# A change to a kernel

A Trainium2 kernel in Tile. Each change is traced through the code before it is run; then its result is given, and at the end why.

## The inputs

From the reference program:

~~~python
D_MODEL = 2048
BATCH = 1
SEQ = 256
DEPTH = 2
D_MIX = D_MODEL
GROUP_W = D_MIX // 4
LRU_W = GROUP_W
LRU_BLOCKS = 8
LRU_BLOCK_W = LRU_W // LRU_BLOCKS
LRU_CONV = 4
LRU_C = 8.0
ATT_HEADS = 8
ATT_KV_HEADS = 2
ATT_GROUP = ATT_HEADS // ATT_KV_HEADS
ATT_HEAD_DIM = GROUP_W // ATT_HEADS
ROPE_AXIS = ATT_HEAD_DIM // 2
ROPE_THETA = 10000.0
Q_BLOCK = 128
GRID_W = 64
HY_W = GROUP_W
HY_CONV = 3
HY_ORDER = 2
HY_BANDS = 8
HY_EMB = 2 * HY_BANDS + 1
HY_FFN = 64
HY_TARGET = 1e-2
HY_FAST_DECAY = 0.3
HY_SLOW_DECAY = 1.5
ML_HEADS = 4
ML_HEAD_DIM = GROUP_W // ML_HEADS
ML_CHUNK = 128
D_FF = -(-8 * D_MODEL // 768) * 256
EPS = 1e-6
IN_SIZES = (LRU_W, LRU_W, ATT_HEADS * ATT_HEAD_DIM, ATT_KV_HEADS * ATT_HEAD_DIM, ATT_KV_HEADS * ATT_HEAD_DIM, 3 * HY_W, GROUP_W, GROUP_W, GROUP_W, GROUP_W, 4 * ML_HEADS)
D_IN = sum(IN_SIZES)
kernel_name = 'hybrid_parallel_group_encoder'
~~~

The reference program's inputs, by name, type and shape:

~~~text
x: float32 [1, 256, 2048]
c: float32 [1, 2048]
w_in: float32 [2, 2048, 5392]
b_in: float32 [2, 5392]
w_out: float32 [2, 2048, 2048]
norm_mix_g: float32 [2, 2048]
norm_ffn_g: float32 [2, 2048]
ada_w: float32 [2, 2048, 12288]
ada_b: float32 [2, 12288]
lru_conv_w: float32 [2, 4, 512]
lru_conv_b: float32 [2, 512]
lru_wa: float32 [2, 2, 8, 64, 64]
lru_ba: float32 [2, 2, 512]
lru_wx: float32 [2, 2, 8, 64, 64]
lru_bx: float32 [2, 2, 512]
lru_lambda: float32 [2, 2, 512]
att_q_norm_g: float32 [2, 64]
att_k_norm_g: float32 [2, 64]
hy_conv_w: float32 [2, 3, 1536]
hy_conv_b: float32 [2, 1536]
hy_w1: float32 [2, 17, 64]
hy_b1: float32 [2, 64]
hy_w2: float32 [2, 64, 64]
hy_b2: float32 [2, 64]
hy_w3: float32 [2, 64, 2048]
hy_sin_freq: float32 [2, 64]
hy_decay: float32 [2, 2048]
hy_skip: float32 [2, 2, 512]
ml_norm_g: float32 [2, 512]
ffn_w1: float32 [2, 2048, 5632]
ffn_w3: float32 [2, 2048, 5632]
ffn_w2: float32 [2, 5632, 2048]
final_g: float32 [2048]
~~~

## The kernel

This version passes the check below. Parts that the changes do not touch are left out, as marked.

~~~python
import math
from contextlib import ExitStack
import numpy as np
import concourse.bacc as bacc
import concourse.bass as bass
import concourse.tile as tile
from concourse import mybir
from concourse.bass_utils import run_bass_kernel_spmd
F32 = mybir.dt.float32
F32R = mybir.dt.float32r
AF = mybir.ActivationFunctionType
ALU = mybir.AluOpType
AX = mybir.AxisListType
PSUM = bass.MemoryType.PSUM
P = 128
DEPTH = 2
D = 2048
T = 256
KT = D // P
DFF = 5632
FB = DFF // P
EPS = 1e-6
PARTS = ((0, 15), (15, 30), (30, 44))
BIG = 1e30
_W = dict(b_in=43, nmix=16, nffn=16, ada_b=96, lcw=16, lcb=4, lba=8, lbx=8, lam=8, qg=1, kg=1,
          hcw=36, hcb=12, skip=8, mlg=4, hb1=1, hb2=1, hsf=1, fin=16)
COL = {}
# ... lines 28 to 31 left out
NPAR = _o
_A_X, _A_G, _B_Q, _B_K, _B_V, _C_U, _D_Q, _D_K, _D_V, _D_O, _GATES = (
    0, 512, 1024, 1536, 1664, 1792, 3328, 3840, 4352, 4864, 5376)
def _in_columns():
    c = np.arange(P)
    blocks = []
    for half in range(2):
        for part in range(3):
            for i in range(2):
                blocks.append(_C_U + part * 512 + (half * 2 + i) * P + c)
    for base in (_D_Q, _D_K, _D_V):
        blocks += [base + i * P + c for i in range(4)]
    for i in range(4):
        blocks.append(np.concatenate([_B_Q + 64 * i + np.arange(64), _B_Q + 64 * (i + 4) + np.arange(64)]))
    blocks += [_B_K + c, _B_V + c]
    blocks += [_A_X + i * P + c for i in range(4)]
# ... lines 48 to 50 left out
IN_BLOCKS = _in_columns()
GATE_ROWS = np.concatenate([np.arange(4), 32 + np.arange(4), 64 + np.arange(4), 96 + np.arange(4)])
GATE_COLS = np.concatenate([_GATES + np.arange(4), _GATES + 8 + np.arange(4),
                            _GATES + 4 + np.arange(4), _GATES + 12 + np.arange(4)])
def _out_rows():
    r = [1024 + np.arange(1024)]
    for i in range(4):
        r += [512 + 64 * i + np.arange(64), 512 + 64 * (i + 4) + np.arange(64)]
    return np.concatenate(r + [np.arange(512)])
OUT_ROWS = _out_rows()
def _constants():
    f = np.float32
    c = {}
    c["ident"] = np.eye(P, dtype=f)
    misc = np.zeros((P, 16), f)
    misc[:, 0] = 1.0
# ... lines 67 to 84 left out
    col = np.tile(np.arange(64, dtype=f), T // 64)
# ... lines 86 to 114 left out
    fwd[:, T] = alt
    dft = np.zeros((P, 5, 512))
    for tt in range(2):
        dft[:, tt] = fwd[tt * P:(tt + 1) * P]
        dft[:, 2, tt * T:(tt + 1) * T] = var[tt * P:(tt + 1) * P].reshape(P, T)
    g = np.zeros((512, T))
    g[:T] = 2.0 * np.cos(w).T / 512.0
# ... lines 122 to 124 left out
    for i in range(2):
        dft[:, 3 + i, :T] = g[i * P:(i + 1) * P]
        dft[:, 3 + i, T:] = g[T + i * P:T + (i + 1) * P]
    c["dft"] = dft.astype(f)
    bands = np.linspace(1e-4, 7, 8, dtype=f)
    ang = (f(2.0 * math.pi) * pos / f(T))[:, None] * bands
# ... lines 131 to 133 left out
def _layout(i):
    a = {k: np.asarray(v) for k, v in i.items()}
    o = {}
    o["xT"] = a["x"][0].T.reshape(KT, P, T).transpose(1, 0, 2)
    o["c"] = a["c"]
    win = a["w_in"]
    sel = win[:, :, IN_BLOCKS.reshape(-1)].reshape(DEPTH, KT, P, 21, 256)
    o["w_in"] = sel.transpose(0, 3, 2, 1, 4)
    gate = np.zeros((DEPTH, D, P), win.dtype)
    gate[:, :, GATE_ROWS] = win[:, :, GATE_COLS]
    o["w_gate"] = gate.reshape(DEPTH, KT, P, P).transpose(0, 2, 1, 3)
    o["w_out"] = a["w_out"][:, OUT_ROWS].reshape(DEPTH, KT, P, 8, 256).transpose(0, 3, 2, 1, 4)
    w13 = np.stack([a["ffn_w1"], a["ffn_w3"]], axis=2).reshape(DEPTH, KT, P, 2, FB, P)
    o["w13"] = w13.transpose(0, 4, 2, 1, 3, 5).reshape(DEPTH, FB, P, KT, 256)
    o["w2"] = a["ffn_w2"].reshape(DEPTH, FB, P, 8, 256).transpose(0, 3, 2, 1, 4)
    o["ada"] = a["ada_w"].transpose(0, 2, 1).reshape(DEPTH, 96, P, D)
    def cols(v):
        return v.reshape(-1, P).T
    par = np.zeros((P, DEPTH, NPAR), np.float32)
    for l in range(DEPTH):
        def put(name, v):
            par[:v.shape[0], l, COL[name]:COL[name] + v.shape[1]] = v
# ... lines 156 to 158 left out
        put("b_in", b.T)
        put("nmix", cols(a["norm_mix_g"][l]))
        put("nffn", cols(a["norm_ffn_g"][l]))
        put("ada_b", cols(a["ada_b"][l]))
        put("lcw", cols(a["lru_conv_w"][l]))
        put("lcb", cols(a["lru_conv_b"][l]))
        put("lba", cols(a["lru_ba"][l]))
        put("lbx", cols(a["lru_bx"][l]))
        put("lam", cols(a["lru_lambda"][l]))
        put("qg", np.tile(a["att_q_norm_g"][l], 2)[:, None])
        put("kg", np.tile(a["att_k_norm_g"][l], 2)[:, None])
        put("hcw", cols(a["hy_conv_w"][l]))
        put("hcb", cols(a["hy_conv_b"][l]))
        put("skip", cols(a["hy_skip"][l]))
        put("mlg", cols(a["ml_norm_g"][l]))
        put("hb1", a["hy_b1"][l][:, None])
        put("hb2", a["hy_b2"][l][:, None])
        put("hsf", a["hy_sin_freq"][l][:, None])
        put("fin", cols(a["final_g"]))
    o["par"] = par
    lg = np.zeros((DEPTH, P, 2, 2, 4, P), np.float32)
    for k, name in enumerate(("lru_wa", "lru_wx")):
        w = a[name]
        for b in range(8):
            h = 64 * (b % 2)
            lg[:, h:h + 64, k, :, b // 2, h:h + 64] = w[:, :, b].transpose(0, 2, 1, 3)
    o["lru_w"] = lg.reshape(DEPTH, P, 16 * P)
    o["hy_w1"] = a["hy_w1"]
    o["hy_w2"] = a["hy_w2"]
    o["hy_w3"] = a["hy_w3"]
    o["hy_decay"] = a["hy_decay"]
    for k, v in _constants().items():
        o["k_" + k] = v
    return {k: np.ascontiguousarray(v) for k, v in o.items()}
LEAD, OUT_LEAD = 3, 5
class Lazy:
    def __init__(self, n, make):
        self.n, self.make, self.made = n, make, []
    def __len__(self):
        return self.n
    def __getitem__(self, k):
        while len(self.made) <= k:
            self.made.append(self.make(len(self.made)))
        return self.made[k]
class Net:
    NRAW, NHL, NADA = 5, 3, 2
    BUFS = dict(h=16, y=16, p=8, s=11, e=5)
    TAGS = dict(h="h", hw="h", dec="h", w3="h", pl="h",
                dft="y", spec="y", sl="y", yc="y", yd="y", yb="y", ya="y", g="y", lr="y", li="y", ad="p",
                p="p",
                he="s", hz="s", vt="s", hn="s", mask="s", gs="s", bs="s", ve="s", ht="s", hd="s",
                rope="s", perm="s", avt="s", aq="s", lw="s", xc="s", lh="s", lb="s",
                hsq="e", hs="e", ta="e", tb="e", me="e", pe="e", pt="e", lt="e")
    def __init__(self, ctx, tc, d):
        self.tc, self.nc, self.d = tc, tc.nc, d
        self.n = 0
        self.last = None
        e = ctx.enter_context
        self.cp = e(tc.tile_pool(name="cp", bufs=1))
        self.wp = e(tc.tile_pool(name="wp", bufs=self.NHL))
        self.sp = e(tc.tile_pool(name="sp", bufs=1))
        self.tp = e(tc.tile_pool(name="tp", bufs=5))
        self.yp = e(tc.tile_pool(name="yp", bufs=12))
        self.pa = e(tc.tile_pool(name="pa", bufs=3, space=PSUM))
        self.pm = e(tc.tile_pool(name="pm", bufs=5, space=PSUM))
        nc = self.nc
        self.par = self.cp.tile([P, DEPTH, NPAR], F32, name="par")
        nc.sync.dma_start(self.par, d["par"])
        self.ident = self.cp.tile([P, P], F32, name="ident")
        nc.sync.dma_start(self.ident, d["k_ident"])
        self.misc = self.cp.tile([P, 16], F32, name="misc")
        nc.sync.dma_start(self.misc, d["k_misc"])
        self.one = self.misc[:, 0:1]
    def nm(self, s):
        self.n += 1
        return f"{s}_{self.n}"
    def slot(self, s, dt=F32):
        tag = self.TAGS[s]
        return self.sp.tile([P, 512], dt, tag=tag, name=self.nm(s), bufs=self.BUFS[tag])
    def tmp(self, s, tag="tmp"):
        return self.tp.tile([P, T], F32, tag=tag, name=self.nm(s))
    def mtmp(self, s):
        return self.tmp(s, "mtmp")
    def tiny(self, n, s="v", tag="tiny"):
        t = self.yp.tile([P, 20], F32, tag=tag, name=self.nm(s))
        return t[:, :n]
    def bank(self, s="m"):
        return self.pm.tile([P, 512], F32, tag="m", name=self.nm(s))
    def pc(self, l, name, i=0, n=1):
        c = COL[name] + i
        return self.par[:, l, c:c + n]
    def load(self, dst, src):
        if self.last is None:
            self.nc.sync.dma_start(dst, src)
        else:
            with self.tc.issue_after(self.last):
                self.nc.sync.dma_start(dst, src)
    def weights(self, items):
        self.items = items
        self.n_dma = self.n_split = self.n_use = 0
        self.raw, self.hl = {}, {}
    def _load(self):
        ap, n = self.items[self.n_dma]
        t = self.wp.tile([P, 1024], F32, tag="raw", name=self.nm("raw"), bufs=self.NRAW)
        self.last = self.nc.sync.dma_start(t[:, :n], ap).ins
        self.raw[self.n_dma] = t
        self.n_dma += 1
    def _split(self):
        k = self.n_split
        n = self.items[k][1]
        t = self.raw.pop(k)
        with self.tc.high_priority(offset=1500):
            hi = self.wp.tile([P, 1024], F32R, tag="hi", name=self.nm("hi"))
            lo = self.wp.tile([P, 1024], F32R, tag="lo", name=self.nm("lo"))
            self.nc.scalar.activation(hi[:, :n], t[:, :n], AF.Copy)
            self.nc.vector.tensor_tensor(lo[:, :n], t[:, :n], hi[:, :n].bitcast(F32), ALU.subtract)
        self.hl[k] = (hi, lo)
        self.n_split += 1
    def next_weights(self):
        k = self.n_use
        while self.n_dma < min(len(self.items), k + self.NRAW):
            self._load()
        while self.n_split < min(len(self.items), k + self.NHL):
            self._split()
        self.n_use += 1
        return self.hl.pop(k)
    def abank(self):
        return self.pa.tile([P, 512], F32, tag="a", name=self.nm("a"))
    def product(self, banks, acts, m):
        mm = self.nc.tensor.matmul
        nk = len(acts)
        per = 8 // m
        for done in range(0, nk, per):
            use = [acts[done + i] for i in range(min(per, nk - done))]
            for ps in banks:
                hi, lo = self.next_weights()
                for i, a in enumerate(use):
                    for b in range(m):
                        o = ps[:, b * T:(b + 1) * T]
                        c = slice((i * m + b) * P, (i * m + b + 1) * P)
                        first = done + i == 0
                        last = done + i == nk - 1
                        mm(o, hi[:, c], a[:, :T], start=first and b == 0, stop=False, skip_group_check=True)
                        mm(o, hi[:, c], a[:, T:], start=False, stop=False, skip_group_check=True)
                        mm(o, lo[:, c], a[:, :T], start=False, stop=last, skip_group_check=True)
    def products(self, n, lead, acts):
        banks = [self.abank() if i < 3 else self.bank("a") for i in range(lead)]
        self.product(banks, acts, 2)
        yield from banks
        for _ in range(n - lead):
            ps = self.abank()
            self.product([ps], acts, 2)
            yield ps
    def split(self, dst, src):
        self.nc.scalar.activation(dst[:, :T], src, AF.Copy)
        self.nc.vector.tensor_tensor(dst[:, T:], src, dst[:, :T].bitcast(F32), ALU.subtract)
    def ada_init(self, order):
        nc = self.nc
        self.cb = self.cp.tile([P, D], F32, name="cb")
        nc.sync.dma_start(self.cb, self.d["c"].to_broadcast([P, D]))
        nc.scalar.activation(self.cb, self.cb, AF.Silu)
        self.mod = [self.cp.tile([P, 96], F32, name=f"mod{l}") for l in range(DEPTH)]
        self.acc = [self.cp.tile([P, 96, 2], F32, name=f"acc{l}") for l in range(DEPTH)]
        self.ada_items = [(l, b, h) for l, b in order for h in range(2)]
        self.ada_at = 0
        self.part = self.cp.tile([P, 32, 2], F32, name="part")
        self.ada_left = 0.0
    def ada(self, n, wide=False):
        nc = self.nc
        self.ada_left += n
        while self.ada_left >= 0.999 and self.ada_at < len(self.ada_items):
            self.ada_left -= 1
            l, b, h = self.ada_items[self.ada_at]
            self.ada_at += 1
            if wide and self.ada_at % 3:
                for q in range(2):
                    c = slice(h * 1024 + q * 512, h * 1024 + q * 512 + 512)
                    t = self.slot("ad")
                    self.load(t, self.d["ada"][l, b, :, c])
                    nc.vector.scalar_tensor_tensor(t, t, 1.0, self.cb[:, c], ALU.mult, ALU.mult,
                                                   accum_out=self.part[:, b, q:q + 1])
                nc.vector.tensor_tensor(self.acc[l][:, b, h:h + 1], self.part[:, b, 0:1], self.part[:, b, 1:2], ALU.add)
                if h == 1:
                    self.ada_sum(l, b)
                continue
            t = self.wp.tile([P, 1024], F32, tag="ada", name=self.nm("ada"), bufs=self.NADA)
            self.load(t, self.d["ada"][l, b, :, h * 1024:(h + 1) * 1024])
            nc.vector.scalar_tensor_tensor(t, t, 1.0, self.cb[:, h * 1024:(h + 1) * 1024], ALU.mult, ALU.mult,
                                           accum_out=self.acc[l][:, b, h:h + 1])
            if h == 1:
                self.ada_sum(l, b)
    def ada_sum(self, l, b):
        self.nc.vector.scalar_tensor_tensor(self.mod[l][:, b:b + 1], self.acc[l][:, b, 0:1], self.acc[l][:, b, 1:2],
                                            self.pc(l, "ada_b", b), ALU.add, ALU.add)
    def modc(self, l, j, k=0, n=1):
        return self.mod[l][:, j * 16 + k:j * 16 + k + n]
    def rsqrt(self, v, n):
        nc = self.nc
        r, a = self.tiny(n, "r"), self.tiny(n, "a")
        nc.scalar.activation(a, v, AF.Sqrt)
        nc.vector.reciprocal(r, a)
        b, c = self.tiny(n, "b"), self.tiny(n, "c")
        nc.vector.tensor_tensor(b, r, r, ALU.mult)
        nc.vector.scalar_tensor_tensor(b, b, -0.5, v, ALU.mult, ALU.mult)
        nc.vector.scalar_tensor_tensor(c, b, 1.5, r, ALU.add, ALU.mult)
        return c
    def square(self, k):
        nc = self.nc
        if k == 0:
            self.sq = self.cp.tile([P, T], F32, tag="sq", name=self.nm("sq"))
            nc.scalar.activation(self.sq, self.x[0], AF.Square)
            self.sqs = [self.sq]
            return
        t = self.tmp("sq")
        nc.scalar.activation(t, self.x[k], AF.Square)
        if k < KT - 2:
            nc.gpsimd.tensor_tensor(self.sq, self.sq, t, ALU.add)
        else:
            self.sqs.append(t)
    def rstd(self):
        nc = self.nc
        ps = self.bank("ss")
        for n, sq in enumerate(self.sqs):
            for tt in range(2):
                nc.tensor.matmul(ps[:, tt:tt + 1], sq[:, tt * P:(tt + 1) * P], self.one, start=n + tt == 0, stop=n == 2,
                                 skip_group_check=True)
        v, r = self.tiny(2), self.tiny(2)
        nc.vector.tensor_scalar(v, ps[:, :2], 1.0 / D, EPS, ALU.mult, ALU.add)
        nc.gpsimd.tensor_tensor(r, v, self.misc[:, 6:8], ALU.pow)
        pb = self.bank("rb")
        for tt in range(2):
            nc.tensor.transpose(pb[:, tt * P:(tt + 1) * P], r[:, tt:tt + 1].to_broadcast([P, P]), self.ident)
        return pb[:, :T]
    def norm(self, l, gname, jsh, jsc):
        nc = self.nc
        rb = self.rstd()
        def make(k):
            if self.first:
                self.ada(4, wide=True)
                self.first = k < KT - 1
            g = self.tiny(1, "g", "tinyn")
            nc.vector.scalar_tensor_tensor(g, self.modc(l, jsc, k), 1.0, self.pc(l, gname, k), ALU.add, ALU.mult)
            t = self.tmp("h")
            nc.vector.scalar_tensor_tensor(t, self.x[k], g, rb, ALU.mult, ALU.mult)
            h = self.slot("h", F32R)
            sh = self.modc(l, jsh, k)
            nc.scalar.activation(h[:, :T], t, AF.Identity, bias=sh)
            nc.vector.scalar_tensor_tensor(h[:, T:], t, sh, h[:, :T].bitcast(F32), ALU.add, ALU.subtract)
            return h
        return Lazy(KT, make)
    def dft(self):
        k = []
        for i in range(5):
            t = self.slot("dft")
            self.load(t, self.d["k_dft"][:, i])
            k.append(t)
        return k
    def sine(self, ps, b, sf):
        nc = self.nc
        z, n = self.mtmp("z"), self.mtmp("n")
        hi = float(np.float32(2 * math.pi))
        lo = float(2 * math.pi - np.float64(np.float32(2 * math.pi)))
        magic = 1.5 * 2.0 ** 23
        q = slice(0, 64)
        nc.vector.tensor_scalar(z[q], ps, b[q], sf[q], ALU.add, ALU.mult)
        nc.vector.tensor_scalar(n[q], z[q], 1.0 / (2 * math.pi), magic, ALU.mult, ALU.add)
        nc.vector.tensor_scalar(n[q], n[q], magic, None, ALU.subtract)
        nc.vector.scalar_tensor_tensor(z[q], n[q], -hi, z[q], ALU.mult, ALU.add)
        nc.vector.scalar_tensor_tensor(z[q], n[q], -lo, z[q], ALU.mult, ALU.add)
        nc.vector.tensor_scalar(z[q], z[q], 3.1415925, -3.1415925, ALU.min, ALU.max)
        h = self.mtmp("sin")
        nc.scalar.activation(h[q], z[q], AF.Sin)
        return h
    def spectra(self):
        nc, d = self.nc, self.d
        ft = self.mtmp("feat")
        nc.sync.dma_start(ft[:17, :], d["k_feat"])
        w, dc, w3 = [], [], {}
        for l in range(DEPTH):
            w.append(self.slot("hw"))
            nc.sync.dma_start(w[l][:17, 0:64], d["hy_w1"][l])
            nc.sync.dma_start(w[l][:64, 64:128], d["hy_w2"][l])
        for l in range(DEPTH):
            dc.append(self.slot("dec"))
            nc.sync.dma_start(dc[l][:4, :], d["hy_decay"][l].rearrange("(q c) -> q c", q=4))
            nc.scalar.activation(dc[l][:4, :], dc[l][:4, :], AF.Abs)
            for q in range(4):
                w3[l, q] = self.slot("w3")
                nc.sync.dma_start(w3[l, q][:64, :], d["hy_w3"][l, :, q * 512:(q + 1) * 512])
        dft = self.dft()
        h = [ft[:17, :]] * DEPTH
        for c, n, b in ((0, 17, "hb1"), (64, 64, "hb2")):
            for l in range(DEPTH):
                ps = self.bank()
                nc.tensor.matmul(ps[:64, :T], w[l][:n, c:c + 64], h[l], start=True, stop=True)
                h[l] = self.sine(ps[:64, :T], self.pc(l, b), self.pc(l, "hsf"))[:64, :]
        self.kept = nc.dram_tensor("spectra", (DEPTH, 2, 2, 3, P, 512), F32, kind="Internal").ap()
        self.rs = [[None, None] for _ in range(DEPTH)]
        for l in range(DEPTH):
            both = [self.spectrum(l, o, dft, h[l], w3, dc[l]) for o in range(2)]
            while both:
                both = [g for g in both if next(g, self) is not self]
    def spectrum(self, l, o, dft, h2, w3, dc):
        nc = self.nc
        hs = {}
        sq = self.slot("hsq")
        for dr in range(2):
            q = o * 2 + dr
            dec = self.bank()
            nc.tensor.matmul(dec, self.ident[:4, q:q + 1].to_broadcast([4, P]), dc[:4, :], start=True, stop=True)
            yield
            for tt in range(2):
                ps = self.bank()
                nc.tensor.matmul(ps, h2[:, tt * P:(tt + 1) * P], w3[l, q][:64, :], start=True, stop=True)
                e = self.slot("he")
                nc.scalar.activation(e, dec, AF.Exp, scale=self.misc[:, 4 + tt:5 + tt])
                nc.vector.tensor_tensor(e, ps, e, ALU.mult)
                hs[dr, tt] = e
                if dr == 0 and tt == 0:
                    nc.scalar.activation(sq, e, AF.Square)
                else:
                    s = self.slot("hs")
                    nc.scalar.activation(s, e, AF.Square)
                    nc.gpsimd.tensor_tensor(sq, sq, s, ALU.add)
                yield
        pl, mi = {}, {}
        for tt in range(2):
            f, b = hs[0, tt], hs[1, tt]
            m, mn = self.misc[:, 3 - 3 * tt:4 - 3 * tt], self.misc[:, 8 + tt:9 + tt]
            pl[tt], mi[tt] = self.slot("pl"), b
            nc.vector.scalar_tensor_tensor(pl[tt], b, m, f, ALU.mult, ALU.add)
            nc.vector.scalar_tensor_tensor(b, b, mn, f, ALU.mult, ALU.add)
            yield
        def tf(cols, src, tiles):
            ps = self.bank()
            for tt in range(2):
                nc.tensor.matmul(ps, cols(tt), src[tt], start=tt == 0, stop=tt == 1)
            for k, c in tiles:
                for hf in range(2):
                    if (k, hf) not in sl:
                        sl[k, hf] = self.slot("sl")
                    nc.scalar.activation(sl[k, hf][:, c * T:(c + 1) * T], ps[:, hf * T:(hf + 1) * T], AF.Copy)
        sl = {}
        tf(lambda tt: dft[tt][:, 0:P], pl, [(0, 0)])
        yield
        tf(lambda tt: dft[2][:, tt * T:tt * T + P], mi, [(0, 1), (1, 0)])
        yield
        tf(lambda tt: dft[2][:, tt * T + P:tt * T + T], pl, [(1, 1)])
        yield
        tf(lambda tt: dft[tt][:, P:2 * P], pl, [(2, 0)])
        yield
        tf(lambda tt: dft[tt][:, 3 * P:4 * P], mi, [(2, 1)])
        for (k, hf), t in sl.items():
            nc.scalar.dma_start(self.kept[l, hf, o, k], t)
        ps = self.bank()
        for ci in range(4):
            nc.tensor.matmul(ps[:, ci:ci + 1], sq[:, ci * P:(ci + 1) * P], self.one, start=True, stop=True)
        v = self.tiny(4)
        nc.vector.tensor_scalar(v, ps[:, :4], EPS, None, ALU.add)
        self.rs[l][o] = self.rsqrt(v, 4)
        yield
    def spectra_of(self, l, hf):
        s = []
        for o in range(2):
            s.append([self.slot("spec") for _ in range(3)])
            for k in range(3):
                self.load(s[o][k], self.kept[l, hf, o, k])
        return s
    def taps(self, src, dst, w, b, left):
        nc = self.nc
        nc.scalar.activation(dst, src, AF.Identity, bias=b, scale=w[left])
        for j, wj in enumerate(w):
            s = left - j
            if s > 0:
                nc.vector.scalar_tensor_tensor(dst[:, s:], src[:, :T - s], wj, dst[:, s:], ALU.mult, ALU.add)
            elif s < 0:
                nc.vector.scalar_tensor_tensor(dst[:, :s], src[:, -s:], wj, dst[:, :s], ALU.mult, ALU.add)
    def hyena(self, l, hf, pv, dft, spec, rs):
        nc = self.nc
        z = []
        for part in range(3):
            dst = self.slot("hz")
            for ci in range(2):
                ch = part * 4 + hf * 2 + ci
                self.taps(pv[part][:, ci * T:(ci + 1) * T], dst[:, ci * T:(ci + 1) * T],
                          [self.pc(l, "hcw", j * 12 + ch) for j in range(3)], self.pc(l, "hcb", ch), 1)
            z.append(dst)
        cur = z[0]
        for o in range(2):
            pt = self.bank()
            for tt in range(2):
                for ci in range(2):
                    nc.tensor.transpose(pt[:, tt * T + ci * P:tt * T + (ci + 1) * P],
                                        cur[:, ci * T + tt * P:ci * T + (tt + 1) * P], self.ident)
            vt = self.slot("vt")
            nc.scalar.activation(vt, pt, AF.Copy)
            ys = []
            for i in range(2):
                pu = self.bank()
                for c, base in ((0, 0), (1, 2)):
                    for tt in range(2):
                        nc.tensor.matmul(pu[:, c * T:(c + 1) * T], dft[tt][:, (base + i) * P:(base + i + 1) * P],
                                         vt[:, tt * T:(tt + 1) * T], start=tt == 0, stop=tt == 1)
                ta, tb = self.slot("ta"), self.slot("tb")
# ... lines 563 to 570 left out
                nc.gpsimd.tensor_tensor(tb[:, :T], tb[:, :T], tb[:, T:], ALU.add)
                ys.append((ta, tb))
            py = self.bank()
            nxt = self.slot("hn")
            for ci in range(2):
                o_ = py[:, ci * T:(ci + 1) * T]
                for i in range(2):
                    for c in range(2):
                        nc.tensor.matmul(o_, ys[i][c][:, ci * P:(ci + 1) * P],
                                         dft[3 + i][:, c * T:(c + 1) * T], start=(i, c) == (0, 0), stop=(i, c) == (1, 1))
                n_ = nxt[:, ci * T:(ci + 1) * T]
                nc.scalar.activation(n_, cur[:, ci * T:(ci + 1) * T], AF.Copy, scale=self.pc(l, "skip", o * 4 + hf * 2 + ci))
# ... lines 583 to 587 left out
        for ci in range(2):
            y = self.slot("yc", F32R)
            self.split(y, cur[:, ci * T:(ci + 1) * T])
            out.append(y)
        return out
    def attention(self, l, pq, pkv):
# ... lines 594 to 600 left out
        for tt in range(2):
            nc.tensor.transpose(pt[:, tt * P:(tt + 1) * P], pkv[:, T + tt * P:T + (tt + 1) * P], self.ident)
        vt = self.slot("avt")
        nc.scalar.activation(vt[:, :T], pt[:, :T], AF.Copy)
        ps = self.bank()
        for i in range(5):
            sq = self.mtmp("asq")
            nc.scalar.activation(sq, src[i], AF.Square)
            for tt in range(2):
                c = tt * 10 + i * 2
                nc.tensor.matmul(ps[:, c:c + 2], sq[:, tt * P:(tt + 1) * P], self.misc[:, 1:3], start=True, stop=True)
        v = self.tiny(20)
        nc.vector.tensor_scalar(v, ps[:, :20], 1.0 / 64, EPS, ALU.mult, ALU.add)
        r = self.rsqrt(v, 20)
        ps = self.bank()
        for tt in range(2):
            nc.tensor.transpose(ps[:10, tt * P:(tt + 1) * P], r[:, tt * 10:tt * 10 + 10], self.ident)
        rt = self.mtmp("rt")
        nc.scalar.activation(rt[:10, :], ps[:10, :T], AF.Copy)
        rot = []
        for i in (4, 0, 1, 2, 3):
            pb = self.bank()
            nc.tensor.matmul(pb[:, :T], perm[(i + 1) // 4][:10, (i + 1) % 4 * P:((i + 1) % 4 + 1) * P], rt[:10, :],
                             start=True, stop=True)
            q, a = self.slot("aq"), self.mtmp("aa")
            nc.vector.scalar_tensor_tensor(q[:, :T], src[i], self.pc(l, "kg" if i == 4 else "qg"), pb[:, :T],
                                           ALU.mult, ALU.mult)
            pr = self.bank()
            nc.tensor.matmul(pr[:, :T], perm[0][:, :P], q[:, :T], start=True, stop=True)
            nc.vector.tensor_tensor(a, pr[:, :T], rope[:, T:], ALU.mult)
            nc.gpsimd.tensor_tensor(q[:, T:], q[:, :T], rope[:, :T], ALU.mult)
            nc.vector.tensor_tensor(q[:, :T], q[:, T:], a, ALU.add)
            rot.append(q)
        k, qs = rot[0], rot[1:]
        out = []
        for i in range(4):
            half = [slice(hh * 64, hh * 64 + 64) for hh in range(2)]
            sc, pe, pT = [], [], []
            for hh in range(2):
                sc.append(self.bank())
                for qt in range(2):
                    nc.tensor.matmul(sc[hh][:, qt * T:(qt + 1) * T], qs[i][half[hh], qt * P:(qt + 1) * P],
                                     k[half[hh], :T], start=True, stop=True)
            for hh in range(2):
                mx, sm = self.tiny(2), self.tiny(2)
                nc.vector.tensor_reduce(mx, sc[hh].rearrange("p (a b) -> p a b", a=2), AX.X, ALU.max)
                nc.vector.tensor_scalar(mx, mx, -0.125, None, ALU.mult)
                pe.append(self.slot("pe"))
                for qt in range(2):
                    c = slice(qt * T, (qt + 1) * T)
# ... lines 651 to 656 left out
            for hh in range(2):
                pb = self.bank()
                for kt in range(2):
                    for qt in range(2):
                        nc.tensor.transpose(pb[:, kt * T + qt * P:kt * T + (qt + 1) * P],
                                            pe[hh][:, qt * T + kt * P:qt * T + (kt + 1) * P], self.ident)
                pT.append(self.slot("pt"))
                nc.scalar.activation(pT[hh], pb, AF.Copy)
            po = self.bank()
            for hh in range(2):
                for kt in range(2):
                    nc.tensor.matmul(po[half[hh], :T], vt[:, kt * P + hh * 64:kt * P + hh * 64 + 64],
                                     pT[hh][:, kt * T:(kt + 1) * T], start=kt == 0, stop=kt == 1)
            y = self.slot("yb", F32R)
            self.split(y, po[:, :T])
            out.append(y)
        return out
    def mlstm(self, l, pq, pk, pv, gates):
# ... lines 675 to 677 left out
        a, lf = self.mtmp("ga"), self.mtmp("lf")
        nc.scalar.activation(a, gates, AF.Abs)
        nc.scalar.activation(a, a, AF.Exp, scale=-1.0)
        nc.scalar.activation(a, a, AF.Ln, bias=1.0)
        nc.vector.scalar_tensor_tensor(lf, gates, 0.0, a, ALU.min, ALU.subtract)
        ps = self.bank()
# ... lines 684 to 699 left out
        ps = self.bank()
        for tt in range(2):
# ... lines 702 to 707 left out
        for tt in range(2):
# ... lines 709 to 720 left out
        for hp in range(2):
# ... lines 722 to 747 left out
            for tt in range(2):
# ... lines 749 to 769 left out
                for j in range(2):
# ... lines 771 to 776 left out
                    nc.scalar.activation(s[:, :P], o, AF.Square, accum_out=ss[:, k:k + 1])
        v = self.tiny(8)
        nc.vector.tensor_scalar(v, ss, 1.0 / P, EPS, ALU.mult, ALU.add)
        r = self.rsqrt(v, 8)
        out = []
        for hp in range(2):
            pb = self.bank()
            for tt in range(2):
                for j in range(2):
                    o = ht[tt, hp][:, j * P:(j + 1) * P]
                    k = tt * 4 + hp * 2 + j
                    nc.vector.tensor_scalar(o, o, r[:, k:k + 1], None, ALU.mult)
                    nc.tensor.transpose(pb[:, j * T + tt * P:j * T + (tt + 1) * P], o, self.ident)
            hn = self.slot("hd")
            for j in range(2):
                nc.scalar.activation(hn[:, j * T:(j + 1) * T], pb[:, j * T:(j + 1) * T], AF.Copy,
                                     scale=self.pc(l, "mlg", hp * 2 + j))
            out.append(hn)
        return out
    def softplus(self):
        nc = self.nc
        lam = self.cp.tile([P, DEPTH, 8], F32, name="lam")
        x, z, z2, s = (self.cp.tile([P, DEPTH, 8], F32, name=n) for n in ("sx", "sz", "sz2", "ss"))
        for l in range(DEPTH):
            nc.vector.tensor_copy(lam[:, l], self.pc(l, "lam", 0, 8))
        nc.scalar.activation(x, lam, AF.Abs)
        nc.scalar.activation(x, x, AF.Exp, scale=-1.0)
        nc.vector.tensor_scalar(z, x, 2.0, None, ALU.add)
        nc.vector.reciprocal(z, z)
        nc.vector.tensor_tensor(z, z, x, ALU.mult)
        nc.vector.tensor_tensor(z2, z, z, ALU.mult)
        nc.vector.tensor_scalar(s, z2, 2.0 / 17, 2.0 / 15, ALU.mult, ALU.add)
        for k in range(13, 0, -2):
            nc.vector.tensor_tensor(s, s, z2, ALU.mult)
            nc.vector.tensor_scalar(s, s, 2.0 / k, None, ALU.add)
        nc.vector.tensor_tensor(s, s, z, ALU.mult)
        nc.vector.tensor_scalar(lam, lam, -1.0, 0.0, ALU.mult, ALU.max)
        nc.vector.tensor_tensor(s, s, lam, ALU.add)
        self.sp4 = self.cp.tile([P, DEPTH, 8], F32, name="sp4")
        self.sp8 = self.cp.tile([P, DEPTH, 8], F32, name="sp8")
        nc.vector.tensor_scalar(self.sp4, s, 4.0, None, ALU.mult)
        nc.vector.tensor_scalar(self.sp8, s, -8.0, None, ALU.mult)
    def rglru(self, l, px):
# ... lines 820 to 824 left out
        for i in range(2):
            t = self.slot("xc")
            for j in range(2):
                k = i * 2 + j
                self.taps(px[i][:, j * T:(j + 1) * T], t[:, j * T:(j + 1) * T],
                          [self.pc(l, "lcw", q * 4 + k) for q in range(4)], self.pc(l, "lcb", k), 2)
            xc.append(t)
        it = [(dr, i, j) for dr in range(2) for i in range(2) for j in range(2)]
        r, gi, th = ({(dr, i): self.slot(n) for dr in range(2) for i in range(2)} for n in ("lr", "li", "lt"))
        def cut(j):
            return slice(j * T, (j + 1) * T)
        for dr in range(2):
            for i in range(2):
                for g, t, bn in ((0, r, "lba"), (1, gi, "lbx")):
                    ps = self.bank()
                    for j in range(2):
                        k = i * 2 + j
                        nc.tensor.matmul(ps[:, cut(j)], wg[g * 2 + dr][:, k * P:(k + 1) * P], xc[i][:, cut(j)],
                                         start=True, stop=True)
                        nc.scalar.activation(t[dr, i][:, cut(j)], ps[:, cut(j)], AF.Sigmoid,
                                             bias=self.pc(l, bn, dr * 4 + k))
# ... lines 846 to 869 left out
    def gated(self, h, g, s):
        out = []
        for i in range(2):
            self.nc.vector.tensor_tensor(h[i], h[i], g[i], ALU.mult)
            for j in range(2):
                y = self.slot(s, F32R)
                self.split(y, h[i][:, j * T:(j + 1) * T])
                out.append(y)
        return out
    def proj(self, l, h, blk, func=AF.Identity, scale=False):
        nc = self.nc
        ps = next(self.banks)
        o = self.slot("p")
        for b in range(2):
# ... lines 884 to 887 left out
            else:
                nc.scalar.activation(o[:, c], ps[:, c], func, bias=self.pc(l, "b_in", blk + b))
        self.ada(self.rate)
        return o
    def mixer(self, l, h):
        nc = self.nc
        yc = []
        self.banks = self.products(21, LEAD, h)
        dft = None
        for hf in range(2):
            pv = [self.proj(l, h, hf * 6 + i * 2) for i in range(3)]
            dft = dft or self.dft()
            spec = self.spectra_of(l, hf)
            yc += self.hyena(l, hf, pv, dft, spec, self.rs[l])
        dq = [self.proj(l, h, 12 + i * 2, scale=True) for i in range(2)]
        dk = [self.proj(l, h, 16 + i * 2) for i in range(2)]
        dv = [self.proj(l, h, 20 + i * 2) for i in range(2)]
        ps = self.abank()
# ... lines 906 to 919 left out
    def add_to_stream(self, l, acts, jg, squares, lead):
        for j, ps in enumerate(self.products(8, lead, acts)):
            for b in range(2):
                k = j * 2 + b
                self.nc.vector.scalar_tensor_tensor(self.x[k], ps[:, b * T:(b + 1) * T], self.modc(l, jg, k),
                                                    self.x[k], ALU.mult, ALU.add)
                if squares:
                    self.square(k)
            self.ada(self.rate)
    def ffn(self, l, h):
        nc = self.nc
        for p, (k0, k1) in enumerate(PARTS):
            gs = []
            for ps in self.products(k1 - k0, 1 if p else LEAD, h):
# ... lines 934 to 937 left out
                self.split(g, s)
                gs.append(g)
                self.ada(32 / 14 if p == 0 else self.rate)
            self.add_to_stream(l, gs, 5, p == len(PARTS) - 1, 1)
    def weight_items(self):
        d, it = self.d, []
        def put(aps, k0, k1, w=256):
            per = 1024 // w
            for k in range(k0, k1, per):
                n = min(per, k1 - k)
                it.extend((ap[:, k:k + n, :].rearrange("p a b -> p (a b)"), n * w) for ap in aps)
        def pairs(aps, lead, k0=0, k1=KT):
            put(aps[:lead], k0, k1)
            for ap in aps[lead:]:
                put([ap], k0, k1)
        for l in range(DEPTH):
            w = [d["w_in"][l, j] for j in range(21)]
            pairs(w[:12], LEAD)
            put([d["w_gate"][l]], 0, KT, P)
            pairs(w[12:], 1)
            pairs([d["w_out"][l, j] for j in range(8)], OUT_LEAD)
            for p, (k0, k1) in enumerate(PARTS):
                pairs([d["w13"][l, j] for j in range(k0, k1)], 1 if p else LEAD)
                pairs([d["w2"][l, j] for j in range(8)], 1, k0, k1)
        return it
    def run(self, out):
        nc, d = self.nc, self.d
        xs = self.cp.tile([P, KT, T], F32, name="x")
        self.x = [xs[:, k] for k in range(KT)]
        for q in range(4):
            nc.sync.dma_start(xs[:, q * 4:q * 4 + 4], d["xT"][:, q * 4:q * 4 + 4])
        for k in range(KT):
            self.square(k)
        order = [(0, j * 16 + k) for k in range(16) for j in (1, 0)]
        order += [(0, j * 16 + k) for j in (2, 4, 3, 5) for k in range(16)]
        order += [(1, j * 16 + k) for j in (1, 0, 2, 4, 3, 5) for k in range(16)]
        self.ada_init(order)
        self.first = True
        h = self.norm(0, "nmix", 0, 1)
        self.spectra()
        self.weights(self.weight_items())
        self.bqs = self.cp.tile([P, DEPTH, 4], F32, name="bqs")
        nc.vector.tensor_scalar(self.bqs, self.par[:, :, COL["b_in"] + 12:COL["b_in"] + 16], P ** -0.5, None, ALU.mult)
        self.softplus()
        rates = ((96 / 29, 64 / 50), (96 / 29, 0.0))
        for l in range(DEPTH):
            h = h or self.norm(l, "nmix", 0, 1)
            self.rate = rates[l][0]
            y = self.mixer(l, h)
            self.add_to_stream(l, y, 2, True, OUT_LEAD)
            h = self.norm(l, "nffn", 3, 4)
            self.rate = rates[l][1]
            self.ffn(l, h)
            h = None
        rb = self.rstd()
        for q in range(4):
            t = self.wp.tile([P, 4, T], F32, tag="raw", name=self.nm("o"), bufs=self.NRAW)
            for i in range(4):
                k = q * 4 + i
                nc.vector.scalar_tensor_tensor(t[:, i], self.x[k], self.pc(0, "fin", k), rb, ALU.mult, ALU.mult)
            nc.sync.dma_start(out[:, q * 4:q * 4 + 4], t)
def kernel(**inputs):
    arrays = _layout(inputs)
    nc = bacc.Bacc("TRN2", target_bir_lowering=False, num_devices=1)
    d = {k: nc.dram_tensor("in_" + k, v.shape, F32, kind="ExternalInput").ap() for k, v in arrays.items()}
    out = nc.dram_tensor("out_0", (P, KT, T), F32, kind="ExternalOutput").ap()
    with tile.TileContext(nc) as tc, ExitStack() as ctx:
        Net(ctx, tc, d).run(out)
    r = run_bass_kernel_spmd(nc, [{"in_" + k: v for k, v in arrays.items()}], core_ids=[0])
    return np.ascontiguousarray(r.results[0]["out_0"].transpose(2, 1, 0)).reshape(1, T, D)
~~~

## The check

Each version is built for the chip and then run in the instruction-level simulator with its race detector on. The run must end, and the outputs must be finite and agree with the reference within bounds. A version can fail by a data race, a semaphore race, a deadlock, NaN or inf, wrong values, a read of memory that it has not written, or a refusal by the build. The simulator fills memory that was never written with NaN and refuses most reads of bytes that still belong to an earlier tile. Tile gives a tile its slot at its first write; tiles of one tag take their slots in the order in which the code first writes them, while other ready work may be reordered; a deadlock over slots is found when the kernel is built.

## Change 1, to the kernel above

~~~diff
--- before.py
+++ after.py
@@ -191,6 +191,7 @@
         o["k_" + k] = v
     return {k: np.ascontiguousarray(v) for k, v in o.items()}
 LEAD, OUT_LEAD = 3, 5
+PRE = 8
 class Lazy:
     def __init__(self, n, make):
         self.n, self.make, self.made = n, make, []
@@ -203,7 +204,7 @@
 class Net:
     NRAW, NHL, NADA = 5, 3, 2
     BUFS = dict(h=16, y=16, p=8, s=11, e=5)
-    TAGS = dict(h="h", hw="h", dec="h", w3="h", pl="h",
+    TAGS = dict(h="h", w3="y", pl="s",
                 dft="y", spec="y", sl="y", yc="y", yd="y", yb="y", ya="y", g="y", lr="y", li="y", ad="p",
                 p="p",
                 he="s", hz="s", vt="s", hn="s", mask="s", gs="s", bs="s", ve="s", ht="s", hd="s",
@@ -274,12 +275,15 @@
             self.nc.vector.tensor_tensor(lo[:, :n], t[:, :n], hi[:, :n].bitcast(F32), ALU.subtract)
         self.hl[k] = (hi, lo)
         self.n_split += 1
-    def next_weights(self):
+    def fetch(self):
         k = self.n_use
         while self.n_dma < min(len(self.items), k + self.NRAW):
             self._load()
         while self.n_split < min(len(self.items), k + self.NHL):
             self._split()
+    def next_weights(self):
+        k = self.n_use
+        self.fetch()
         self.n_use += 1
         return self.hl.pop(k)
     def abank(self):
@@ -393,9 +397,8 @@
         nc = self.nc
         rb = self.rstd()
         def make(k):
-            if self.first:
-                self.ada(4, wide=True)
-                self.first = k < KT - 1
+            while self.ada_at < 4 * k + 4 and not l and jsh == 0:
+                self.ada(1, wide=True)
             g = self.tiny(1, "g", "tinyn")
             nc.vector.scalar_tensor_tensor(g, self.modc(l, jsc, k), 1.0, self.pc(l, gname, k), ALU.add, ALU.mult)
             t = self.tmp("h")
@@ -433,43 +436,54 @@
         nc, d = self.nc, self.d
         ft = self.mtmp("feat")
         nc.sync.dma_start(ft[:17, :], d["k_feat"])
-        w, dc, w3 = [], [], {}
+        w = self.cp.tile([64, DEPTH, P], F32, name="hw")
         for l in range(DEPTH):
-            w.append(self.slot("hw"))
-            nc.sync.dma_start(w[l][:17, 0:64], d["hy_w1"][l])
-            nc.sync.dma_start(w[l][:64, 64:128], d["hy_w2"][l])
-        for l in range(DEPTH):
-            dc.append(self.slot("dec"))
-            nc.sync.dma_start(dc[l][:4, :], d["hy_decay"][l].rearrange("(q c) -> q c", q=4))
-            nc.scalar.activation(dc[l][:4, :], dc[l][:4, :], AF.Abs)
-            for q in range(4):
-                w3[l, q] = self.slot("w3")
-                nc.sync.dma_start(w3[l, q][:64, :], d["hy_w3"][l, :, q * 512:(q + 1) * 512])
+            nc.sync.dma_start(w[:17, l, 0:64], d["hy_w1"][l])
+            nc.sync.dma_start(w[:64, l, 64:], d["hy_w2"][l])
+        w3 = self.third(0)
         dft = self.dft()
         h = [ft[:17, :]] * DEPTH
         for c, n, b in ((0, 17, "hb1"), (64, 64, "hb2")):
             for l in range(DEPTH):
                 ps = self.bank()
-                nc.tensor.matmul(ps[:64, :T], w[l][:n, c:c + 64], h[l], start=True, stop=True)
+                nc.tensor.matmul(ps[:64, :T], w[:n, l, c:c + 64], h[l], start=True, stop=True)
                 h[l] = self.sine(ps[:64, :T], self.pc(l, b), self.pc(l, "hsf"))[:64, :]
         self.kept = nc.dram_tensor("spectra", (DEPTH, 2, 2, 3, P, 512), F32, kind="Internal").ap()
         self.rs = [[None, None] for _ in range(DEPTH)]
         for l in range(DEPTH):
-            both = [self.spectrum(l, o, dft, h[l], w3, dc[l]) for o in range(2)]
-            while both:
+            both = [self.spectrum(l, o, dft, h[l], w3) for o in range(2)]
+            for n in range(14):
                 both = [g for g in both if next(g, self) is not self]
-    def spectrum(self, l, o, dft, h2, w3, dc):
+                self.early(2.2)
+                if n == 6 and l + 1 < DEPTH:
+                    w3 = self.third(l + 1)
+    def third(self, l):
+        w3 = [self.slot("w3") for _ in range(4)]
+        for q in range(4):
+            self.nc.sync.dma_start(w3[q][:64, :], self.d["hy_w3"][l, :, q * 512:(q + 1) * 512])
+        dc = w3[0][64:68, :]
+        self.nc.sync.dma_start(dc, self.d["hy_decay"][l].rearrange("(q c) -> q c", q=4))
+        self.nc.scalar.activation(dc, dc, AF.Abs)
+        return w3
+    def early(self, n):
+        self.ada(min(n, 64 - self.ada_at), wide=True)
+        k = min(self.ada_at // 4, KT)
+        if k:
+            self.h0[k - 1]
+        if k >= PRE and not self.n_dma:
+            self.fetch()
+    def spectrum(self, l, o, dft, h2, w3):
         nc = self.nc
         hs = {}
         sq = self.slot("hsq")
         for dr in range(2):
             q = o * 2 + dr
             dec = self.bank()
-            nc.tensor.matmul(dec, self.ident[:4, q:q + 1].to_broadcast([4, P]), dc[:4, :], start=True, stop=True)
+            nc.tensor.matmul(dec, self.ident[64:68, 64 + q:65 + q].to_broadcast([4, P]), w3[0][64:68, :], start=True, stop=True)
             yield
             for tt in range(2):
                 ps = self.bank()
-                nc.tensor.matmul(ps, h2[:, tt * P:(tt + 1) * P], w3[l, q][:64, :], start=True, stop=True)
+                nc.tensor.matmul(ps, h2[:, tt * P:(tt + 1) * P], w3[q][:64, :], start=True, stop=True)
                 e = self.slot("he")
                 nc.scalar.activation(e, dec, AF.Exp, scale=self.misc[:, 4 + tt:5 + tt])
                 nc.vector.tensor_tensor(e, ps, e, ALU.mult)
@@ -972,10 +986,10 @@
         order += [(0, j * 16 + k) for j in (2, 4, 3, 5) for k in range(16)]
         order += [(1, j * 16 + k) for j in (1, 0, 2, 4, 3, 5) for k in range(16)]
         self.ada_init(order)
-        self.first = True
-        h = self.norm(0, "nmix", 0, 1)
+        self.weights(self.weight_items())
+        self.h0 = h = self.norm(0, "nmix", 0, 1)
+        self.early(8)
         self.spectra()
-        self.weights(self.weight_items())
         self.bqs = self.cp.tile([P, DEPTH, 4], F32, name="bqs")
         nc.vector.tensor_scalar(self.bqs, self.par[:, :, COL["b_in"] + 12:COL["b_in"] + 16], P ** -0.5, None, ALU.mult)
         self.softplus()
~~~

### Trace

1. Hunks in order.
- `PRE = 8`: new constant.
- `TAGS`: "hw" and "dec" removed; "w3" moves to tag y (16 slots), "pl" to tag s (11 slots); tag h holds only `h`.
- `fetch` split out of `next_weights`; tags raw, hi, lo.
- `make`: the `self.first` gate becomes a loop on `ada_at`.
- `spectra`: `w` becomes one cp tile `[64, 2, 128]`; `w3` is loaded per layer by `third`; 14 fixed trips, each calling `early(2.2)`.
- `third`: four y slots, decay in `w3[0][64:68]`. `early`: calls `ada`, `h0[k - 1]`, `fetch`.
- `spectrum`: decay matmul on partitions 64 to 67, `w3[q]`.
- `run`: `weights`, `h0` and `early(8)` come before `spectra`.

2. Do 14 trips finish each generator? Yields: 2 × (1 + 2) = 6, then 2 in the `pl` loop, 4 between `tf` calls, 1 at the end: 13. Trips n = 0..12 run all code, n = 13 drops the generators. `self.rs[l][o]` is set at n = 12. `w3` is last read at n = 5; `third(l + 1)` at n = 6 rebinds only the name in `spectra`, and layer 1's generators are created afterwards with the new list. Closed.

3. Are `mod` columns written before `make(k)` reads them? `order` begins (0,16), (0,0), (0,17), (0,1); each block has two halves, so tile k needs items 4k..4k+3. `early(8)`: `ada_at` = 8, k = 2, `h0[1]` makes tiles 0 and 1. Each trip adds 2.2: `ada_at` 10, 12, 14, 16, 19 and on; after 14 trips 8 + 30.8 gives 38; `min(n, 64 - self.ada_at)` caps it near trip 26. The fractional remainder: when `ada_at` is 63, n = 1 and `ada_left` below 2, so at most 64 or, with a remainder of 0.999 or more, one extra item; `part[:, b]` has 32 columns and item 64 has b = 32 with `ada_at` 65, 65 % 3 = 2, a wide item. Run by hand: the cumulative total after trip m is 8 + 2.2m; m = 25 gives 63.0, `ada_at` 63, remainder about 0; m = 26 adds 1, giving 64; m = 27 adds 0. No overrun. All 16 `h` tiles are made by the end of `spectra`, filling tag h exactly, which explains the tag moves.

4. New operands. `dc` DMA into partitions 64..67 of `w3[0]`, Abs in place on ScalarE. The matmul takes `ident[64:68, 64 + q]` and `w3[0][64:68]`, both starting at partition 64; the Trainium skill, "TensorE: Matmul & The Clock Gate", lists 64 as a legal row position. Column 64 + q selects row q of the decay, as before. `w[:17, l, 0:64]` and `w[:64, l, 64:]` are read exactly where written. The `dec` bank has a single TensorE writer, so no two row tiles share it.

5. Tag y. Live in layer 0: 4 `w3`, 5 `dft`: 9. At n = 6 four more are written while the old four are releasable. `sl`: six keys per generator, 12 in all, released by the DMA at n = 12. Peak: 5 `dft` + 4 `w3` of layer 1 + 12 `sl` = 21 against 16? By trip: n = 8 writes (0,0), (0,1) for each generator, 4 tiles, total 13. n = 9 writes k = 1 for o = 0: 2 tiles, 15; for o = 1: `sl[1,0]` is the 16th, `sl[1,1]` the 17th. The 17th needs a release. The `dft` tiles 0 to 2 are read in layer 1. The `w3` of layer 1 is released by matmuls of layer 1. `dft[3]` and `dft[4]`: `tf` reads only `dft[tt]` for tt = 0, 1 and `dft[2]`, so tiles 3 and 4 have no reader in `spectra` (`mixer` loads its own) and free after their DMA. Corrected count: 3 + 4 + 12 = 19 if nothing is released.

6. Can some `sl` tiles free early? Each store `nc.scalar.dma_start(self.kept[l, hf, o, k], t)` depends only on its own tile, and ready work may be reordered. Room for `sl` is 16 − 7 = 9. First writes: four at n = 8, four at n = 9 (8 in all). `sl[0, hf]` gets its second half `(0, 1)` at n = 9, so those four are complete and storable, without a new slot. `sl[1, hf]` completes at n = 10. The k = 2 tiles at n = 11 find freed slots. Tag y does not close a cycle.

7. Tag s (11). `he`: 4 per generator, 8 live, since `mi[tt]` is `b` in place and `f` lives until both `pl` lines. n = 6: `pl[0]` of o = 0 is the 9th, then `f` = `hs[0,0]` frees; likewise each later `pl`: peak 9, steady 8 until n = 11, 12. Layer 1's `he` tiles follow those releases. Closed.

8. Tag m (5 PSUM banks). New: `rb` from `rstd` is read by every `make(k)`, so it holds one bank until tile 15, late in layer 1 of `spectra`. Four remain. Two `dec` banks live (one per generator), plus one `ps` at a time: 4 of 5 with `rb`. At n = 3 the new `dec` follows the last Exp on the old one. In the passing version `rb` was also held through `spectra`, as `make` ran lazily in the mixer; the count of 1 + 2 + 1 closes it independently.

9. Tag "tiny" (12 slots): `self.rs` holds 4 results, `make` uses "tinyn". Tag p (8): `ad` tiles are written by DMA and consumed by one VectorE instruction, none held. Tag mtmp (5): `ft`, `h[0]`, `h[1]` unchanged; `make` uses "tmp".

10. `fetch` at k ≥ 8 (`ada_at` 32, trip 11 of layer 0): loads 5 raw tiles, splits 3, exactly `NRAW` and `NHL`; no slot is exceeded and `not self.n_dma` stops a repeat. From then `self.last` is set and `load` issues after the fifth raw DMA, which needs a fresh slot only. `next_weights` at k = 0 then finds `n_dma` = 5, `n_split` = 3 and pops `hl[0]`. No cycle on the SP queue.

11. Later `ada` budget. Before, 64 items ran during the first products; now they run earlier, and the mixer's calls (partly left out) start at 64 as before. `ada_left` enters the mixer near 0 in both. The `jsh == 0 and not l` loop is idle afterwards.

12. Space. New cp tile: 2 × 128 × 4 = 1024 bytes per partition; tag sizes unchanged, `BUFS` unchanged. Listed: sp 56 × 2 KiB = 112, wp 13 × 4 = 52, tp 10, x 16, cb 8, `par` about 2.5, the rest about 5: near 205.5 KiB against about 208. In bytes: 114688 + 53248 + 10240 + yp 24 × 80 = 1920 + 16384 + 8192 + `par` 2416 + ident 512 + misc 64 + mod 768 + acc 1536 + part 256 + sq 1024 + small about 500 + new 1024 = 212772, against about 208 KiB. The margin is about 220 bytes before padding; the exact usable size and padding are not shown.

13. Weighing. No race, stale read or wrong index was found. Two risks remain: SBUF room, with a margin of a few hundred bytes by estimate, and tag y, where 19 nominal tiles meet 16 slots and the per-tile store of `sl[0, hf]` at `nc.scalar.dma_start(self.kept[l, hf, o, k], t)` must be scheduled ahead of its code position. That store is ready after n = 9 and frees four slots. The forecast is a pass, with a slot deadlock or lack of space as the alternatives.

Verdict before the run: it passes the check (chance of passing: 57 in 100).

### Result

The version was refused by the build.

~~~text
ValueError: Not enough space for pool "yp" with 2.25 kb per partition, max_allocated=0 in MemoryType.SB. There was 2 kb per partition left
  Pool allocated at kernel.py:222
  line 1018, in kernel: with tile.TileContext(nc) as tc, ExitStack() as ctx:
~~~

## Trying a fix

The message says that pool "yp", at line 222, asks for 2.25 kb per partition where 2 kb was left. The pool has tags "tiny" and "tinyn", 12 buffers each. `tiny` allocates `[P, 20]` in F32, 80 bytes, padded to 96, so 24 × 96 = 2304 bytes, the printed 2.25 kb. Step 12 counted 24 × 80 = 1920 and missed that padding. The line that set it off is the new `w = self.cp.tile([64, DEPTH, P], F32, name="hw")`, which costs 2 × 128 × 4 = 1024 bytes in every partition. A repair has to supply about 256 bytes. The only printed user of "tinyn" is `g = self.tiny(1, "g", "tinyn")`, one column wide. Giving that tag the width it asks for makes each slot 32 bytes and saves 12 × 64 = 768 bytes, with no slot count changed and `w` kept resident.

~~~diff
--- before.py
+++ after.py
@@ -242,5 +242,5 @@
         return self.tmp(s, "mtmp")
     def tiny(self, n, s="v", tag="tiny"):
-        t = self.yp.tile([P, 20], F32, tag=tag, name=self.nm(s))
+        t = self.yp.tile([P, 20 if tag == "tiny" else n], F32, tag=tag, name=self.nm(s))
         return t[:, :n]
     def bank(self, s="m"):
~~~

Pool "yp" falls to 12 × 96 + 12 × 32 = 1536 bytes, 1.5 kb against 2 kb left, so the space fault should close even if the printed 2 is rounded. Every tag keeps its buffers, and `tiny` results keep 20 columns. A left-out wider use of "tinyn" would shrink the saving, which is unlikely. The larger risk is a fault hidden until now, chiefly tag y, where 12 `sl` tiles meet 9 free slots and rely on early stores. Chance of passing: 70 in 100.

The patched version passed the check.

The run confirms that narrower "tinyn" slots let the build place all pools and that no fault was hidden behind the refusal; the feared slot deadlock over tag y did not appear. It does not confirm the 32-byte slot size or the exact 1536 bytes, and the patched version was not run on a chip. The patch cures the fault for the check, gives up no overlap or part of the change, and adds no order.

## Why change 1 failed

The message names the deciding limit, the space left in a partition for pool "yp", and its 2.25 kb is met only with each slot padded: all SBUF pools, so padded, must fit the partition together. "hw" and "dec" used to borrow slots of tag h, which `BUFS` still keeps at 16, so moving the weights into `cp` returned nothing. Before the change the new tile's 1024 bytes were free, likely 3072 in all, and they covered "yp", the SBUF pool opened last.

On a chip. The build refuses this version, so no program exists and nothing reaches a chip.

The trace in hindsight. Step 12 reached the place and left it open: "The margin is about 220 bytes before padding; the exact usable size and padding are not shown." The padding of `yp` adds 384 bytes, which exceeds that margin alone. The step also gave "`par` 2416", while the entries of `_W` add to 296, so 2 × 296 × 4 = 2368 (the lines that compute `NPAR` are left out). With both corrections the sum is 213108 against about 208 KiB, already over. The first estimate of step 12, "the rest about 5: near 205.5 KiB", is also false: its own byte list gives about 7.4 KiB for the rest and 212772 bytes, 207.8 KiB, in all. A margin of 220 bytes, spread over 24 slots of 80 bytes and many small `cp` tiles, could not be read as a pass, yet step 13 forecast one. The second risk, tag y in steps 5 and 6, did not occur: the patched version keeps those lines and passes, so step 6's conclusion holds.

To carry over. When a change adds a permanent SBUF tile to a kernel already near the partition limit and shrinks no tag, add the pools with each slot padded (here 80 bytes took 96), times `bufs`, per tag. A margin smaller than that padding points to a refusal by the build.
